# A change to a kernel

A Trainium2 kernel in Tile. Each change is traced through the code before it is run; then its result is given, and at the end why.

## The inputs

From the reference program:

~~~python
D_MODEL = 2048
BATCH = 1
SEQ = 256
DEPTH = 1
CHUNK = 64
Q_BLOCK = 128
SB_HEADS = 8
SB_HEAD_DIM = 128
D_SB = SB_HEADS * SB_HEAD_DIM
D_CONV = D_MODEL // 2
CONV_WIDTH = 31
D_FF = 4 * D_MODEL
EPS = 1e-6
IN_SPLITS = (D_SB, D_SB, D_SB, D_CONV, D_CONV, D_MODEL, D_MODEL)
D_IN = sum(IN_SPLITS)
MEM_LEN = 256
RMS_EPS = 1e-6
DN_HEAD_DIM = 128
DN_WIDTH = D_MODEL // 2
DN_HEADS = DN_WIDTH // DN_HEAD_DIM
DN_CONV = 4
DN_CHUNK = 64
RW_HEAD_DIM = 64
RW_WIDTH = D_MODEL - DN_WIDTH
RW_HEADS = RW_WIDTH // RW_HEAD_DIM
RW_DECAY_LORA = 64
RW_AAA_LORA = 64
RW_GATE_LORA = 128
RW_GN_EPS = 64e-5
DN_COLS = 4 * DN_WIDTH + 2 * DN_HEADS
RW_COLS = 3 * RW_WIDTH + RW_DECAY_LORA + RW_AAA_LORA + RW_GATE_LORA
IN_COLS = DN_COLS + RW_COLS
XA_HEADS = 4
XA_HEAD_DIM = 128
XA_WIDTH = XA_HEADS * XA_HEAD_DIM
FFN_HIDDEN = 4 * D_MODEL
_drawn_inputs = setup_inputs
def setup_inputs(seed=0):
    out = dict(first_inputs(seed))
    for name, value in second_inputs(seed + 1).items():
        if name != "x":
            out[name + "_2"] = value
    return out
def setup_inputs(seed=0):
    import zlib
    import numpy as np
    out = dict(_drawn_inputs(seed))
    spreads = {}
    factors = {'g_conv_ln': 3.865,
     'b_conv_ln': 4.654,
     'g_post_mix': 3.362,
     'g_pre_mlp': 3.772,
     'g_post_mlp': 4.06,
     'mix_norm_w_2': 4.854,
     'dn_norm_w_2': 64.0,
     'rw_w2_2': 64.0,
     'rw_a0_2': 5.393,
     'rw_a2_2': 5.964,
     'rw_k_k_2': 64.0,
     'rw_k_a_2': 8.0,
     'rw_ln_w_2': 175.908,
     'rw_ln_b_2': 200.0,
     'xa_norm_w_2': 42.911,
     'mem_norm_w_2': 43.053,
     'ffn_norm_w_2': 35.328,
     'final_norm_w_2': 21.082}
    for name, (base, spread) in spreads.items():
        noise = np.random.default_rng([zlib.crc32(name.encode()), seed]).standard_normal(out[name].shape)
        drawn = base * np.exp(spread * noise) if base else spread * noise
        out[name] = jnp.asarray(drawn.astype(out[name].dtype))
    for name, factor in factors.items():
        out[name] = (out[name] * factor).astype(out[name].dtype)
    return out
~~~

## The kernel

This version passes the check below. Parts that the changes do not touch are left out, as marked.

~~~python
from contextlib import ExitStack
import numpy as np
import concourse.bass as bass
import concourse.tile as tile
from concourse import mybir
F32 = mybir.dt.float32
F32R = mybir.dt.float32r
AF = mybir.ActivationFunctionType
ALU = mybir.AluOpType
AX = mybir.AxisListType
PSUM = bass.MemoryType.PSUM
T = 256
KT = 16
E_ = mybir.EngineType
_PV = {}
_PVN = [0]
def _pv(name, n):
    _PV[name] = _PVN[0]
    _PVN[0] += n
for _n, _c in [
    ("g_pre_mix", 16), ("b_in", 72), ("w_dw", 31 * 8), ("b_dw", 8), ("g_conv_ln", 8), ("b_conv_ln", 8),
    ("g_post_mix", 16), ("g_pre_mlp", 16), ("g_post_mlp", 16), ("mix_norm", 16), ("dn_conv", 4 * 24),
# ... lines 23 to 27 left out
_CS = {}
_CSN = [0]
# ... lines 30 to 41 left out
    c0 = np.zeros((128, _CSN[0]), np.float32)
    c0[:, 0:128] = j == t
    c0[:, 128:256] = 1.0
    c1 = np.zeros((128, _C1N), np.float32)
# ... lines 46 to 65 left out
MMC = 0.1088
MAN = {E_.PE}
PE_ENG = E_.PE
KAPPA = float(np.exp(-0.5))
class Flow:
    def __init__(self, tc, off):
        self.tc, self.off = tc, off
        self.clock = 0.0
        self.chains = []
        self.ev = {(n, -1) for n in ("rwa", "rwb", "rws", "dna")} | {("rws", -2), ("dna", -2)}
    def add(self, gen, lat):
        self.chains.append([self.clock + lat, None, gen])
    def run(self, fill):
        blocked = None
        while self.chains or fill:
            live = [c for c in self.chains if c[1] is None or c[1] in self.ev]
            c = next((c for c in live if c[0] <= self.clock), None)
            if c is None and fill and (blocked is None or blocked in self.ev):
                try:
                    blocked = next(fill)
                except StopIteration:
                    fill = None
                continue
            c = c or min(live, key=lambda c: c[0])
            self.clock = max(self.clock, c[0])
            try:
                with self.tc.high_priority(self.off) if self.off else ExitStack():
                    r = next(c[2])
                c[1] = r if isinstance(r, tuple) else None
                if c[1] is None:
                    c[0] = self.clock + r
            except StopIteration:
                self.chains.remove(c)
class Counted:
    def __init__(self, eng, flow):
        self.eng, self.flow = eng, flow
    def matmul(self, ps, a, b, **k):
        n = b.free_size() if hasattr(b, "free_size") else int(np.prod(b.shape[1:]))
        self.flow.clock += max(n, 128) / 600.0
        return self.eng.matmul(ps, a, b, **k)
    def transpose(self, *a):
        self.flow.clock += 0.109
        return self.eng.transpose(*a)
class Builder:
    def __init__(self, tc, d):
        self.tc, self.nc, self.d = tc, tc.nc, d
        self.te = self.nc.tensor
        self.LU, self.LV, self.EC, self.UN, self.OFF, self.LB, self.LS, self.WA, self.RA, self.LD, self.LG, self.L = 2.0, 2.0, 3, 2, 0, 10.0, 1.4, 5, 2, 2.5, 16.0, 1.6
        self.ERW, self.EDN = self.nc.gpsimd, self.nc.vector
    def col(self, name, i=0):
        c = _PV[name] + i
        return self.pv[:, c:c + 1]
    def raw(self, src, i):
        r = self.wp.tile([128, 1024], F32, tag="raw", name="raw", bufs=self.b_raw)
        self.nc.sync.dma_start(r, src[:, i * 1024:i * 1024 + 1024])
        return r
    def wsplit(self, raw, j):
        nc = self.nc
        hi = self.wp.tile([128, 512], F32R, tag="hi", name="hi", bufs=self.b_hi)
        lo = self.wp.tile([128, 512], F32R, tag="lo", name="lo", bufs=self.b_hi)
        r = raw[:, j * 512:j * 512 + 512]
        nc.scalar.copy(hi, r)
        nc.vector.tensor_tensor(lo, r, hi[:].bitcast(F32), ALU.subtract)
        return hi, lo
    def load(self, src):
        w = []
        for i in range(2):
            raw = self.raw(src, i)
            w += [self.wsplit(raw, j) for j in range(2)]
        return w
    def mm3(self, ps, w, j, act, first, last):
        hi, lo = w[j // 4]
        j %= 4
        s = slice(j * 128, j * 128 + 128)
        nc = self.nc
        nc.tensor.matmul(ps, hi[:, s], act[:, 0], start=first, stop=False)
        nc.tensor.matmul(ps, hi[:, s], act[:, 1], start=False, stop=False)
        nc.tensor.matmul(ps, lo[:, s], act[:, 0], start=False, stop=last)
    def pmm(self):
        self.mmn += 1
        return self.pp.tile([128, T], F32, tag=self.mmt[self.mmn % len(self.mmt)], name="mm", bufs=2)
    def psm(self, n, tag=None):
        return self.pp.tile([128, n], F32, tag=tag or self.pst, name="sm", bufs=2)
    def proj(self, src, acts):
        w = self.load(src)
        ps = self.pmm()
        n = len(acts)
        for k in range(n):
            self.mm3(ps, w, k, acts[k], k == 0, k == n - 1)
        return ps
    def group(self, srcs, acts, first=None):
        pss = [self.pmm() for _ in srcs]
        n = len(acts)
        for i in range(2):
            raws = first if first and i == 0 else [self.raw(src, i) for src in srcs]
            for j in range(2):
                for c, ps in enumerate(pss):
                    w = [self.wsplit(raws[c], j)]
                    for k in range(4):
                        a = (i * 2 + j) * 4 + k
                        self.mm3(ps, w, k, acts[a], a == 0, a == n - 1)
        return pss
    def act(self, name="act"):
        return self.ap_.tile([128, 2, T], F32R, tag="act", name=name)
    def xtile(self, i):
        return self.per.tile([128, T], F32, tag=f"x{i}", name=f"x{i}")
    otile = xtile
    def xatile(self, i):
        return self.xp.tile([128, 2, T], F32R, tag=f"xa{i}", name=f"xa{i}")
    def norm(self, gname):
        self.xa, self.nacc = [], self.new_acc("nacc")
        self.ngain = gname
    def norm_step(self, i, pool=False):
        self.xa.append(self.split_gain(self.x[i], self.col(self.ngain, i), self.xatile(i)))
        self.sq_acc(self.nacc, self.x[i], i, pool=pool)
    def norm_end(self):
        self.rs = self.rstd(self.nacc, 2048.0, 1e-6, "rs")
    def split(self, src, a=None):
        a = a or self.act()
        self.nc.scalar.copy(a[:, 0], src)
        self.nc.vector.tensor_tensor(a[:, 1], src, a[:, 0].bitcast(F32), ALU.subtract)
        return a
    def split_gain(self, src, g, a=None):
        a = a or self.act()
        self.nc.scalar.activation(a[:, 0], src, AF.Copy, scale=g)
        self.nc.vector.scalar_tensor_tensor(a[:, 1], src, g, a[:, 0].bitcast(F32), ALU.mult, ALU.subtract)
        return a
    def tmp(self, tag="t", bufs=None):
        tag, bufs = self.alias.get(tag, (tag, bufs or 1))
        return self.tp.tile([128, T], F32, tag=tag, name=tag, bufs=bufs)
    def new_acc(self, tag="acc"):
        return [self.tmp(f"{tag}{i}") for i in range(2)]
    def sq_acc(self, acc, src, i, last=15, pool=False):
        nc = self.nc
        a = acc[i % 2]
        if i < 2:
            nc.scalar.activation(a, src, AF.Square)
            return
        s = self.tmp("sq", 2)
        if pool and i % 2:
            nc.gpsimd.tensor_tensor(s, src, src, ALU.mult)
        else:
            nc.scalar.activation(s, src, AF.Square)
        if i == last:
            acc.append(s)
        else:
            (nc.gpsimd if i % 2 else nc.vector).tensor_tensor(a, a, s, ALU.add)
    def rstd(self, *a):
        self.te = self.nc.tensor
        for _ in self.rstd_steps(*a):
            pass
        return self.rout
    def rstd_steps(self, acc, n, eps, tag):
        nc, te = self.nc, self.te
        c = self.tp.tile([128, 3, 2], F32, tag="rc", name="rc", bufs=2)
        m, y, z = c[:, 0], c[:, 1], c[:, 2]
        ps = self.psm(4)
        na = len(acc)
        for i in range(2):
            for j in range(na):
                te.matmul(ps[:, i:i + 1], acc[j][:, i * 128:i * 128 + 128], self.ones[:, 0:1], start=j == 0, stop=j == na - 1)
        nc.vector.tensor_scalar(m, ps[:, 0:2], 1.0 / n, eps, ALU.mult, ALU.add)
        nc.scalar.activation(y, m, AF.Ln)
        nc.scalar.activation(y, y, AF.Exp, scale=-0.5)
        nc.vector.tensor_tensor(z, y, y, ALU.mult)
        nc.vector.scalar_tensor_tensor(z, z, -0.5, m, ALU.mult, ALU.mult)
        nc.vector.scalar_tensor_tensor(y, z, 1.5, y, ALU.add, ALU.mult)
        yield 3.0
        pb = self.psm(T)
        for i in range(2):
            te.matmul(pb[:, i * 128:i * 128 + 128], y[:, i:i + 1].to_broadcast([128, 128]), self.ident, start=True, stop=True)
        r = self.rp.tile([128, T], F32, tag=tag, name=tag)
        nc.scalar.copy(r, pb)
        self.rout = r
    def sigm(self, out, x):
        nc = self.nc
        nc.scalar.activation(out, x, AF.Abs)
        nc.scalar.activation(out, out, AF.Exp, scale=-1.0)
        nc.scalar.activation(out, out, AF.Ln, bias=1.0)
        nc.vector.scalar_tensor_tensor(out, x, 0.0, out, ALU.min, ALU.subtract)
        nc.scalar.activation(out, out, AF.Exp)
    def ln_exp_tables(self, after):
        with self.tc.issue_after(after.ins):
            self.nc.scalar.preload_act_table_set("natural_log_exp_and_others")
    def vmul(self, a, b, tag="t"):
        t = self.tmp(tag)
        self.nc.vector.tensor_tensor(t, a, b, ALU.mult)
        return t
    def run(self):
        tc, nc, d = self.tc, self.nc, self.d
        self.b_raw, self.b_hi = 4, 6
        self.alias = {}
        self.pst = "sd"
        self.mmt, self.mmn = MM6, 0
        with ExitStack() as es:
            pool = lambda **k: es.enter_context(tc.tile_pool(**k))
            self.per = per = pool(name="per", bufs=1)
            self.wp = pool(name="wp", bufs=2)
            self.rp = pool(name="rp", bufs=1)
            self.xp = pool(name="xp", bufs=1)
            self.pp = pool(name="pp", bufs=2, space=PSUM)
            self.dp = pool(name="dp", bufs=1, space=bass.MemoryType.DRAM)
            self.xs = [self.dp.tile([128, T], F32, name=f"xs{i}") for i in range(KT)]
            self.kv = [self.dp.tile([128, T], F32, name=f"kv{i}") for i in range(4)]
            self.x = [self.xtile(i) for i in range(KT)]
            self.pv = per.tile([128, _PVN[0]], F32, name="pv")
            cst = per.tile([128, _CSN[0]], F32, name="cst")
            self.ident, self.ones = cst[:, 0:128], cst[:, 128:256]
            nc.scalar.dma_start(self.pv, d["pv"])
            nc.scalar.dma_start(cst, d["c0"])
            nc.scalar.preload_act_table_set("natural_log_exp_and_others")
            with ExitStack() as s1:
                self.mix1(s1)
            with ExitStack() as s2:
                self.ffn1(s2)
            with ExitStack() as s3:
                self.mix2(s3)
            with ExitStack() as s4:
                self.xattn(s4)
            with ExitStack() as s5:
                self.ffn2(s5)
    def mem_prep(self):
        nc = self.nc
        first = not hasattr(self, "rm")
        acc = self.new_acc("mac") if first else None
        self.ma = []
        for i in range(KT):
            m = self.tmp("mem", 2)
            nc.sync.dma_start(m, self.d["mem"][i])
            self.ma.append(self.split_gain(m, self.col("mem_norm", i)))
            if first:
                self.sq_acc(acc, m, i)
            yield
        if first:
            self.rm = self.rstd(acc, 2048.0, 1e-6, "rm")
        yield
    def kfill(self, js):
        self.stream(self.d["xa_wk"][j] for j in js)
        for j in js:
            ps = yield from self.punits(self.ma)
            self.nc.sync.dma_start(self.kv[j], self.vmul(ps, self.rm, "mkv"))
    def res_norm(self, acc, ys, js):
        with self.tc.manual_schedule(engines={PE_ENG}):
            self.flow = Flow(self.tc, 0)
            self.te = Counted(self.nc.tensor, self.flow)
            self.flow.add(self.rstd_steps(acc, 2048.0, 1e-6, "rs"), 2.0)
            self.flow.run(self.kfill(js))
        self.res = (ys, self.rout)
    def stage(self, es, nact, ntmp=2):
        pool = lambda **k: es.enter_context(self.tc.tile_pool(**k))
        self.ap_ = pool(name="act", bufs=nact)
        self.tp = pool(name="tmp", bufs=ntmp)
        return pool
    def sumsq(self, tiles):
        acc = self.new_acc()
        for i, t in enumerate(tiles):
            self.sq_acc(acc, t, i, len(tiles) - 1)
        return acc
    def mix1(self, es):
        nc, d = self.nc, self.d
        pool = self.stage(es, 32, 1)
        c1 = pool(name="c1", bufs=1).tile([128, _C1N], F32, name="c1")
        nc.scalar.dma_start(c1, d["c1"])
        negmask, tri = c1[:, 0:384], c1[:, 384:512]
        cvu = pool(name="cvu", bufs=16)
        self.alias = {"pac0": ("acc0", 1), "pac1": ("acc1", 1), "cacc": ("acc0", 1), "mean": ("t2", 1), "mem": ("gt", 6), "mkv": ("k", 1), "nacc0": ("q", 1), "nacc1": ("v", 1)}
        win = lambda j: d["w_in"][j]
        B = lambda j: self.col("b_in", j)
        srcs, raws = [win(32), win(24), win(33), win(25)], []
        for c in range(4):
            raws.append(self.raw(srcs[c], 0))
            for k in range(4 * c, 4 * c + 4):
                nc.sync.dma_start(self.x[k], d["x"][k])
        self.norm("g_pre_mix")
        for i in range(KT):
            self.norm_step(i, True)
        xa = self.xa
        first = self.group(srcs, xa, raws)
        self.norm_end()
        rs = self.rs
        us = []
        for i in range(8):
# ... lines 348 to 352 left out
            u = cvu.tile([128, 30 + T], F32, tag="cvu", name="u")
# ... lines 354 to 360 left out
        for h in range(8):
# ... lines 362 to 376 left out
            z = self.tp.tile([128, 384], F32, tag="z", name="z")
            nc.vector.tensor_tensor(z, pz, negmask, ALU.add)
            e = self.tp.tile([128, 384], F32, tag="e", name="e")
# ... lines 380 to 398 left out
        def gate(i):
            g = []
            for base in (40, 56):
                t = self.tmp("gt", 6)
                nc.vector.tensor_tensor(t, self.proj(win(base + i), xa), rs, ALU.mult)
                self.last_sig = nc.scalar.activation(t, t, AF.Sigmoid, bias=B(base + i))
                g.append(t)
            gates[i] = g
# ... lines 407 to 409 left out
        for i in range(8):
            c = cvu.tile([128, 30 + T], F32, tag="cvu", name="cv")[:, 0:T]
# ... lines 412 to 429 left out
        nc.scalar.activation(mean, pm, AF.Copy, scale=1.0 / 1024)
# ... lines 431 to 442 left out
        def half(i, q, o):
            raw = self.raw(d["w_sc"][i], q)
            ps = self.pmm()
            for j in range(2):
                w = [self.wsplit(raw, j)]
                for k in range(4):
                    self.mm3(ps, w, k, o[j * 4 + k], j + k == 0, j * 4 + k == 7)
            return ps
# ... lines 451 to 462 left out
        ys = [cvu.tile([128, 30 + T], F32, tag="cvu", name="ys")[:, 0:T] for i in range(KT)]
        self.post(d["w_o"], mg, ys, "g_post_mix", self.mem_prep())
        self.boundary("g_pre_mlp")
    def post(self, w, acts, ys, gname, late):
        nc = self.nc
        acc = self.new_acc("pac")
        outs = self.group([w[i] for i in range(4)], acts)
        for i in range(KT):
            ps = outs[i] if i < 4 else self.proj(w[i], acts)
            nc.scalar.activation(ys[i], ps, AF.Copy, scale=self.col(gname, i))
            self.sq_acc(acc, ps, i)
            next(late, None)
        next(late, None)
        self.res_norm(acc, ys, range(2))
    def boundary(self, gname, hook=None):
        nc = self.nc
        ys, r = self.res
        self.norm(gname)
        with self.tc.manual_schedule(engines={E_.DVE, E_.Activation, E_.Pool}):
            for i in range(KT + 1):
                if i < KT:
                    (nc.gpsimd if i % 2 else nc.vector).tensor_tensor(ys[i], ys[i], r, ALU.mult)
                if i:
                    i -= 1
                    (nc.gpsimd if i % 2 else nc.vector).tensor_tensor(self.x[i], ys[i], self.x[i], ALU.add)
                    if hook:
                        hook(i)
                    self.norm_step(i)
        self.norm_end()
    def ffn(self, w1, w2, accumulate, late=None):
        nc = self.nc
        xa, rs = self.xa, self.rs
        def hidden(ps):
            u = self.tmp("u")
            nc.vector.scalar_tensor_tensor(u, ps, 0.0, rs, ALU.max, ALU.mult)
            nc.scalar.activation(u, u, AF.Square)
            return self.split(u)
        def up(j):
            return hidden(self.proj(w1[j], xa))
        cur = [hidden(p) for p in self.group([w1[j] for j in range(4)], xa)] + [up(j) for j in range(4, 8)]
        for g in range(8):
            nxt = [up(8 * (g + 1) + j) for j in range(2)] if g < 7 else []
            for jp in range(8):
                w = self.load(w2[g * 8 + jp])
                for o in range(2):
                    ps = self.pmm()
                    for k in range(8):
                        self.mm3(ps, w, o * 8 + k, cur[k], k == 0, k == 7)
                    accumulate(g, jp * 2 + o, ps)
                    if late and g == 7:
                        next(late)
            if g < 7:
                cur = nxt + [up(8 * (g + 1) + j) for j in range(2, 8)]
    def ffn1(self, es):
# ... lines 517 to 520 left out
        f = [fp.tile([128, T], F32, name=f"f{i}") for i in range(KT)]
        acc = self.new_acc("fac")
        def accumulate(g, i, ps):
            if g == 0:
                nc.scalar.copy(f[i], ps)
            else:
                nc.vector.tensor_tensor(f[i], f[i], ps, ALU.add)
            if g == 7:
                self.sq_acc(acc, f[i], i)
                nc.scalar.activation(f[i], f[i], AF.Copy, scale=self.col("g_post_mlp", i))
        self.ffn(self.d["w_up"], self.d["w_down"], accumulate, self.mem_prep())
        self.res_norm(acc, f, range(2, 4))
        self.boundary("mix_norm", lambda i: nc.sync.dma_start(self.xs[i], self.x[i]))
    def ffn2(self, es):
        nc = self.nc
        self.stage(es, 24)
        xg = es.enter_context(self.tc.tile_pool(name="xg", bufs=1))
        gs = [xg.tile([128, 2, T], F32, name=f"xg{i}") for i in range(8)]
        acc = self.new_acc("fac")
        def accumulate(g, i, ps):
            nc.vector.tensor_tensor(self.x[i], self.x[i], ps, ALU.add)
            if g == 7:
                self.sq_acc(acc, self.x[i], i)
                nc.scalar.activation(gs[i // 2][:, i % 2], self.x[i], AF.Copy, scale=self.col("final_norm", i))
        self.ffn(self.d["w1"], self.d["w2"], accumulate)
        self.rstd(acc, 2048.0, 1e-6, "rs")
        for i, t in enumerate(gs):
            p = i in (3, 7)
            (nc.gpsimd if p else nc.vector).tensor_tensor(t, t, self.rout[:].unsqueeze(1).to_broadcast([128, 2, T]), ALU.mult)
            (nc.sync if i % 2 else nc.scalar).dma_start(self.d["out"][2 * i:2 * i + 2].rearrange("i p t -> p i t"), t)
    def inverse(self, mt, n, nl, tg, P, eng, nx, pz):
        nc, te, c2 = self.nc, self.te, self.c2
        b16 = c2[:, _C2["b16"]]
        d16 = c2[:, _C2["d16"]]
        flat = lambda t, m: t[:].rearrange("p a b -> p (a b)") if m == 3 else t[:].rearrange("p a b c -> p (a b c)")
        tl = lambda shape, tag, **k: self.tp.tile([128] + shape, F32, tag=tg + tag, name=tg + tag, **k)
        dg = tl([n, 128], "b")
        nc.vector.tensor_tensor(dg, mt, b16.unsqueeze(1).to_broadcast([128, n, 128]), ALU.mult)
        uc = tl([n, 16], "u")
        nc.vector.tensor_reduce(uc, dg[:].rearrange("p n (g k) -> p n k g", k=16), AX.X, ALU.add)
        ub = tl([n, 16, 16], "ub")
        h = n // 2
        uds = []
        for q in range(2):
            ud = tl([h, 16, 16], "z", bufs=2)
            (nc.gpsimd if q else nc.vector).tensor_tensor(ud, uc[:, q * h:q * h + h].unsqueeze(2).to_broadcast([128, h, 16, 16]),
                                    d16.unsqueeze(1).unsqueeze(3).to_broadcast([128, h, 16, 16]), ALU.mult)
            uds.append(ud)
        yield self.LD
        for q in range(2):
            pu = self.psm(h * 256, P)
            te.matmul(pu, b16, flat(uds[q], 4), start=True, stop=True)
            uo = flat(ub, 4)[:, q * h * 256:(q + 1) * h * 256]
            if q:
                nc.vector.tensor_copy(uo, pu)
            else:
                nc.scalar.copy(uo, pu)
        pm = self.psm(n * 128, P)
        for c in range(n):
            te.transpose(pm[:, c * 128:c * 128 + 128], mt[:, c], self.ident)
        cm = tl([n, 128], "c")
        nc.scalar.copy(flat(cm, 3), pm)
        y = tl([n, 16], "y")
        nc.gpsimd.tensor_copy(y, d16.unsqueeze(1).to_broadcast([128, n, 16]))
        for j in range(15):
            m = 15 - j
            if j % self.EC == 0:
                yield self.LV if j else self.LU
            t = tl([n, 16], "t")
            eng.tensor_tensor(t[:, :, 0:m], y[:, :, j:j + 1].to_broadcast([128, n, m]), ub[:, :, j, j + 1:], ALU.mult)
            eng.tensor_tensor(y[:, :, j + 1:], y[:, :, j + 1:], t[:, :, 0:m], ALU.add)
        xt = tl([n, 128], "x", bufs=nx)
        nc.vector.tensor_tensor(xt[:].rearrange("p n (g k) -> p n g k", k=16), y[:].unsqueeze(2).to_broadcast([128, n, 8, 16]),
                                            b16.rearrange("p (g k) -> p g k", k=16).unsqueeze(1).to_broadcast([128, n, 8, 16]), ALU.mult)
        yield self.LV
        px = self.psm(n * 128, P)
        for c in range(n):
            te.transpose(px[:, c * 128:c * 128 + 128], xt[:, c], self.ident)
        x = tl([n, 128], "z", bufs=2)
        nc.scalar.copy(flat(x, 3), px)
        for l in range(nl):
            b = 16 << l
            sel = lambda t, h: t[:].rearrange("p n (g h k) -> p n g h k", h=2, k=b)[:, :, :, h, :]
            cmp = lambda t: t[:].rearrange("p (n g k) -> p n g k", n=n, k=b)
            mask = c2[:, _C2["lev"]][:, l * 64:l * 64 + 64].rearrange("p (g k) -> p g k", k=b)
            p1 = self.psm(n * 64, P)
            for c in range(n):
                te.matmul(p1[:, c * 64:c * 64 + 64], cm[:, c], sel(xt, 1)[:, c], start=True, stop=True)
            pf = pz[l] if l < nl - 1 else tl([n, 128], "b")
            nc.vector.tensor_tensor(sel(pf, 1), cmp(p1), mask.unsqueeze(1).to_broadcast([128, n, 64 // b, b]), ALU.mult)
            yield self.L
            p2 = self.psm(n * 64, P)
            for c in range(n):
                te.matmul(p2[:, c * 64:c * 64 + 64], x[:, c], sel(pf, 1)[:, c], start=True, stop=True)
# ... lines 615 to 621 left out
        return xt
    def rnorm(self, ps, scale, eps, tag):
        nc = self.nc
        r = self.tmp(tag)
        nc.scalar.activation(r, ps, AF.Ln, bias=eps, scale=scale)
        nc.scalar.activation(r, r, AF.Exp, scale=-0.5)
        return r
    def shift(self, ps, mu, out, rs):
        nc = self.nc
        p = self.tp.tile([128, T + 1], F32, tag="sp", name="sp")
        nc.gpsimd.memset(p[:, 0:1], 0.0)
        nc.vector.tensor_tensor(p[:, 1:], ps, rs, ALU.mult)
        dd = self.tmp("sd")
        nc.gpsimd.tensor_tensor(dd, p[:, 0:T], p[:, 1:], ALU.subtract)
        nc.vector.scalar_tensor_tensor(out, dd, mu, p[:, 1:], ALU.mult, ALU.add)
    def halves(self, bd, fn):
        for h in range(2):
            s = slice(h * 64, h * 64 + 64)
            fn(bd[s, :, h, :], s)
    @staticmethod
    def c4(ap):
        return ap.rearrange("p (c s) -> p c s", c=4)
    def mix2(self, es):
# ... lines 645 to 647 left out
        cp = pool(name="c2", bufs=1)
        self.c2 = c2 = cp.tile([128, _C2W[0]], F32, name="c2")
        nc.scalar.dma_start(c2, d["c2"])
        xa, rs = self.xa, self.rs
        self.omk = cp.tile([128, 1, 8], F32, name="omk")
        pvs = lambda n: self.pv[:, _PV[n]:_PV[n] + 8]
        nc.vector.tensor_scalar(self.omk[:, 0], pvs("rw_k_a"), -1.0, 1.0, ALU.mult, ALU.add)
        self.bd = bd = {}
        for nm in ("b", "k", "v", "a0", "a1", "m0", "m1"):
            t = cp.tile([128, 4, 2, 2, 64] if nm[0] == "m" else [128, 4, 2, 64], F32, name=f"bd{nm}")
# ... lines 658 to 660 left out
        for n, l in ((4, 0), (2, 0), (2, 1)):
            t = cp.tile([128, n, 128], F32, name=f"pz{n}{l}")
# ... lines 663 to 666 left out
        with ExitStack() as ms:
# ... lines 668 to 672 left out
            self.lw = lw = cp.tile([128, T], F32, name="lw")
            self.shift(pl, self.col("rw_mu", 24), lw, rs)
            self.ln_exp_tables(nc.scalar.activation(lw[0:64], lw[0:64], AF.Tanh))
            self.sg = sg = cp.tile([128, T], F32, name="sg")
# ... lines 677 to 690 left out
        for i in range(KT):
            ps = outs[i] if i < 4 else self.proj(d["w_out"][i], acts)
            nc.vector.tensor_tensor(self.x[i], self.x[i], ps, ALU.add)
    def stream(self, srcs):
        self.wsrc, self.wq, self.wraw, self.wpos = list(srcs), [], [], 0
    def ahead(self, n):
        while len(self.wq) < min(n, 4 * len(self.wsrc)):
            q = len(self.wq)
            while len(self.wraw) < min(q // 2 + self.RA, 2 * len(self.wsrc)):
                r = len(self.wraw)
                self.wraw.append(self.raw(self.wsrc[r // 2], r % 2))
            self.wq.append(self.wsplit(self.wraw[q // 2], q % 2))
    def punits(self, acts):
        ps = self.pmm()
        n = len(acts)
        for k in range(n):
            if k % 4 == 0:
                self.ahead(self.wpos + self.WA)
                self.wpos += 1
            self.mm3(ps, [self.wq[self.wpos - 1]], k % 4, acts[k], k == 0, k == n - 1)
            self.flow.clock += 3 * MMC
            if k % self.UN == self.UN - 1:
                yield None
        return ps
    def fill(self, win, xa, rs, pd, cp):
        nc, fl = self.nc, self.flow
        fl.add(self.dn_gates(pd, rs, cp), 0.0)
# ... lines 718 to 744 left out
    def rwkv(self, i, k, r, v):
        nc, te, c2, lw, sg, bd, fl = self.nc, self.te, self.c2, self.lw, self.sg, self.bd, self.flow
        c4 = self.c4
        bda, mb = bd[f"a{i % 2}"], bd[f"m{i % 2}"]
        blk = c2[:, _C2["blk"]]
        g2 = self.tp.tile([128, 128], F32, tag="g2", name="g2", bufs=2)
        nc.sync.dma_start(g2, self.d["g2"][i])
        wa = self.tp.tile([128, 128], F32, tag="wa", name="wa", bufs=2)
# ... lines 753 to 759 left out
        nc.scalar.activation(zx, pw, AF.Identity, bias=self.col("rw_w0", i))
# ... lines 761 to 763 left out
        fx = self.tp.tile([128, 4], F32, tag="fx", name="fx", bufs=2)
        nc.vector.tensor_copy(fx, c4(cs[:])[:, :, 31])
        dd = self.tmp("dd")
        nc.vector.tensor_tensor(c4(dd[:]), c4(cs[:]), fx[:].unsqueeze(2).to_broadcast([128, 4, 64]), ALU.subtract)
        a = self.tmp("ra")
        zx = self.tmp("cs")
        nc.scalar.activation(zx, pa, AF.Identity, bias=self.col("rw_a0", i))
        self.sigm(a, zx)
        kk = self.tmp("kk")
        nc.scalar.activation(kk, k, AF.Square, scale=self.col("rw_k_k", i))
        yield 2.0
        pn = self.psm(T, "sa")
        te.matmul(pn, blk, kk, start=True, stop=True)
        nc.vector.tensor_tensor(fx[:, 0:3], fx[:, 1:4], c4(dd[:])[:, 0:3, 63], ALU.add)
        nc.scalar.activation(fx[:, 0:3], fx[:, 0:3], AF.Exp, scale=-KAPPA)
        nc.gpsimd.tensor_tensor(sig, dd, sig, ALU.subtract)
        nc.scalar.activation(sig, sig, AF.Exp, scale=-KAPPA)
        em = self.tmp("em")
        nc.scalar.activation(em, dd, AF.Exp, scale=KAPPA)
        nc.scalar.activation(dd, dd, AF.Exp, scale=-KAPPA)
        e0, e1 = sig, dd
        rn = self.tmp("cs")
        nc.vector.tensor_scalar(rn, pn, 1e-24, None, ALU.max)
        nc.scalar.activation(rn, rn, AF.Ln)
        nc.scalar.activation(rn, rn, AF.Exp, scale=-0.5)
        nc.vector.scalar_tensor_tensor(kk, k, self.col("rw_k_k", i), rn, ALU.mult, ALU.mult)
        yield ("rwb", i - 1)
        yield ("rws", i - 2)
        ar = self.tp.tile([128, 4, 2, 64], F32, tag="ar", name="ar", bufs=2)
        nc.vector.scalar_tensor_tensor(ar[:, :, 0], c4(kk[:]), -1.0, c4(e0[:]), ALU.mult, ALU.mult)
        nc.vector.tensor_tensor(ar[:, :, 1], c4(r[:]), c4(e1[:]), ALU.mult)
        nc.vector.tensor_tensor(kk, kk, a, ALU.mult)
        nc.scalar.activation(a, a, AF.Identity, bias=self.omk[:, 0, i:i + 1], scale=self.col("rw_k_a", i))
        kf = a
        nc.vector.tensor_tensor(kf, kf, k, ALU.mult)
        self.halves(bd["b"], lambda o, s: nc.vector.tensor_tensor(o, c4(kk[s]), c4(em[s]), ALU.mult))
        self.halves(bd["k"], lambda o, s: nc.gpsimd.tensor_tensor(o, c4(kf[s]), c4(em[s]), ALU.mult))
        self.halves(bd["v"], lambda o, s: nc.scalar.copy(o, c4(v[s])))
        self.halves(bda, lambda o, s: nc.scalar.copy(o, ar[s, :, 0]))
        nc.gpsimd.tensor_tensor(k, r, kf, ALU.mult)
        nc.scalar.activation(k, k, AF.Copy, scale=self.col("rw_r_k", i))
        yield self.LB
        two = lambda t, c: t[:, c].rearrange("p h s -> p (h s)")
        mr = self.tp.tile([128, 4, 2, 64], F32, tag="mr", name="mr", bufs=2)
        rwm = c2[:, _C2["rwmask"]]
        for q in range(2):
            pmx = self.psm(512, "sm")
            cc = slice(2 * q, 2 * q + 2)
            for c in range(2):
                arc = ar[:, 2 * q + c].rearrange("p a s -> p (a s)")
# ... lines 814 to 825 left out
        te.matmul(pb, blk, k, start=True, stop=True)
# ... lines 827 to 830 left out
        for nm, n in (("v", 4), ("b", 3), ("k", 3)):
# ... lines 832 to 834 left out
            tk[nm] = self.tp.tile([128, n, 128], F32, tag=f"tk{nm}", name=f"tk{nm}", bufs=2)
            nc.scalar.copy(tk[nm], ptr[:].rearrange("p (n s) -> p n s", n=n))
        xt = yield from self.inverse(mbt[:, :, 0], 4, 2, "ir", "sm", self.ERW, 2, self.pz[4])
# ... lines 838 to 840 left out
        S = None
        for c in range(4):
# ... lines 843 to 846 left out
            rh = self.tp.tile([128, 128], F32, tag="rh", name="rh", bufs=2)
# ... lines 848 to 851 left out
            sa = self.tp.tile([128, 128], F32, tag="sa", name="sa", bufs=2)
            nc.vector.tensor_copy(sa, psa)
            yield self.LS
            if c < 3:
# ... lines 856 to 858 left out
                S2 = self.tp.tile([128, 128], F32, tag="S", name="S", bufs=2)
# ... lines 860 to 870 left out
            S = S2
# ... lines 872 to 874 left out
        te.matmul(pm, blk, y, start=True, stop=True)
        nc.vector.scalar_tensor_tensor(y, pm, -1.0 / 64, y, ALU.mult, ALU.add)
        sq = self.tmp("yq")
# ... lines 878 to 880 left out
        te.matmul(pvv, blk, sq, start=True, stop=True)
        rn = self.rnorm(pvv, 1.0 / 64, self.col("epsgn"), "yr")
        nc.vector.tensor_tensor(y, y, rn, ALU.mult)
        nc.scalar.activation(y, y, AF.Identity, bias=self.col("rw_ln_b", i), scale=self.col("rw_ln_w", i))
        nc.gpsimd.tensor_tensor(y, y, bon, ALU.add)
        pg = self.psm(T, "sa")
        te.matmul(pg, g2, sg, start=True, stop=True)
        nc.vector.tensor_tensor(y, y, pg, ALU.mult)
        self.orw[i] = y
    def dn_gates(self, ps, rs, cp):
        nc = self.nc
        G = cp.tile([64, T], F32, name="G")
# ... lines 893 to 900 left out
        nc.scalar.activation(e, e, AF.Exp, scale=-1.0)
        nc.scalar.activation(e, e, AF.Ln, bias=1.0)
        nc.vector.scalar_tensor_tensor(e, x, 0.0, e, ALU.max, ALU.add)
        ea = cp.tile([8, 1], F32, name="ea")
# ... lines 905 to 913 left out
        gc = cp.tile([128, 4, 2, 8], F32, name="gc")
        pv = pt[:].rearrange("p (i x) -> p i x", i=2)
# ... lines 916 to 922 left out
    def dconv(self, h, j, ps, rs):
        nc = self.nc
        p = self.tp.tile([128, T + 3], F32, tag="dp", name="dp")
# ... lines 926 to 936 left out
    def deltanet(self, h, q, k, v):
        nc, te, c2, fl = self.nc, self.te, self.c2, self.flow
        yield ("dn", h - 1)
        kq = self.tp.tile([128, 2, 2, 128], F32, tag="kq", name="kq")
        v2 = lambda t: t.rearrange("p (c s) -> p c s", c=2)
        for n_, (src, sc) in enumerate(((k, 1.0), (q, 128.0 ** -0.5))):
# ... lines 943 to 954 left out
        for n_, src in enumerate((v[:, 0:128], v[:, 128:256], kq[:, 0, 0])):
            te.transpose(ptr[:, n_ * 128:n_ * 128 + 128], src, self.ident)
        tk = self.tp.tile([128, 3, 128], F32, tag="dtk", name="dtk")
# ... lines 958 to 960 left out
        D = self.tp.tile([128, 2, 2, 128], F32, tag="D", name="D")
# ... lines 962 to 968 left out
        mt = self.tp.tile([128, 2, 128], F32, tag="dm", name="dm")
        at = self.tp.tile([128, 2, 128], F32, tag="dat", name="dat")
# ... lines 971 to 976 left out
        xt = yield from self.inverse(mt[:], 2, 3, "id", "sd", self.EDN, 1, self.pz[2])
        dl = D[:, 1, 0, 127:128]
        o = self.otile(8 + h)
        t128 = lambda tag, **kw: self.tp.tile([128, 128], F32, tag=tag, name=tag, **kw)
        for c in range(2):
# ... lines 982 to 994 left out
            if c == 0:
# ... lines 996 to 1000 left out
                S = t128("dS")
# ... lines 1002 to 1013 left out
        sq = self.tmp("dsq")
        nc.scalar.activation(sq, o, AF.Square)
        pn = self.psm(T, "sd")
        te.matmul(pn, self.ones, sq, start=True, stop=True)
# ... lines 1018 to 1021 left out
    def xattn(self, es):
# ... lines 1023 to 1027 left out
        for j in range(4):
            t = mp.tile([128, T], F32, name=f"kv{j}")
# ... lines 1030 to 1037 left out
        self.vs = [mp.tile([128, T], F32, name=f"vs{j}") for j in range(4)]
# ... lines 1039 to 1062 left out
    def heads(self):
        yield from self.rstd_steps(self.nacc, 2048.0, 1e-6, "rs")
        for h in range(4):
            self.flow.add(self.head(h, self.vmul(self.pq[h], self.rout, f"q{h}")), 2.0 + 4 * h)
    def vfill(self):
        self.stream(self.d["xa_wv"][j] for j in range(4))
        for j in range(4):
            ps = yield from self.punits(self.ma)
            self.flow.add(self.vtrans(j, self.vmul(ps, self.rm, "mkv")), 1.5)
    def vtrans(self, j, t):
        pt = self.psm(T, "sa")
        for i in range(2):
            self.te.transpose(pt[:, i * 128:i * 128 + 128], t[:, i * 128:i * 128 + 128], self.ident)
        self.nc.scalar.copy(self.vs[j], pt)
        self.flow.ev.add(("v", j))
        return
        yield
    def head(self, h, q):
        nc, te = self.nc, self.te
        sc = 128.0 ** -0.5
        es = []
        for i in range(2):
            p = self.psm(T, "sm")
            te.matmul(p, q[:, i * 128:i * 128 + 128], self.ks[h], start=True, stop=True)
            mx = self.tp.tile([128, 4], F32, tag="mx", name="mx", bufs=8)
# ... lines 1088 to 1099 left out
        pr = self.tp.tile([128, 512], F32, tag="pr", name="pr", bufs=4)
# ... lines 1101 to 1107 left out
def _tiles(w, kt, outs):
    K, N = w.shape
    g = K // (128 * kt)
    a = w.reshape(g, kt, 128, N // (128 * outs), outs, 128)
    return np.ascontiguousarray(a.transpose(0, 3, 2, 4, 1, 5)).reshape(-1, 128, outs * kt * 128)
def _cols(v):
    return v.reshape(-1, 128).T
def _host(inp):
    f = {k: np.asarray(v)[0] if k != "final_norm_w_2" else np.asarray(v) for k, v in inp.items()}
    xt = lambda a: np.ascontiguousarray(a.T).reshape(KT, 128, T)
# ... lines 1118 to 1125 left out
    R = 4112
    parts = [w[:, R + 3072:R + 3200], w[:, R + 3200:R + 3328], w[:, 4096:4104], z(24), w[:, 4104:4112], z(88)]
# ... lines 1128 to 1143 left out
    pv = np.zeros((128, _PVN[0]), np.float32)
    def put(name, a):
        a = a.reshape(-1)
        n = -(-a.size // 128)
        b = np.zeros(n * 128, np.float32)
        b[:a.size] = a
        pv[:, _PV[name]:_PV[name] + n] = _cols(b)
# ... lines 1151 to 1162 left out
def kernel_body(tc, d):
    Builder(tc, d).run()
def kernel(**inputs):
    import concourse.bacc as _bacc
    from concourse.bass_utils import run_bass_kernel_spmd as _run
    arrays = {f"in_{k}": v for k, v in _host(inputs).items()}
    nc = _bacc.Bacc("TRN2", target_bir_lowering=False, num_devices=1)
    d = {k[3:]: nc.dram_tensor(k, v.shape, F32, kind="ExternalInput").ap() for k, v in arrays.items()}
    d["out"] = nc.dram_tensor("out_0", (KT, 128, T), F32, kind="ExternalOutput").ap()
    with tile.TileContext(nc, schedule_with_timeline_sim=True) as tc:
        kernel_body(tc, d)
    r = _run(nc, [arrays], core_ids=[0])
    o = r.results[0]["out_0"]
    return np.ascontiguousarray(o.reshape(2048, T).T)[None]
~~~

## The check

Each version is built for the chip and then run in the instruction-level simulator with its race detector on. The run must end, and the outputs must be finite and agree with the reference within bounds. A version can fail by a data race, a semaphore race, a deadlock, NaN or inf, wrong values, a read of memory that it has not written, or a refusal by the build. The simulator fills memory that was never written with NaN and refuses most reads of bytes that still belong to an earlier tile. Tile gives a tile its slot at its first write; tiles of one tag take their slots in the order in which the code first writes them, while other ready work may be reordered; a deadlock over slots is found when the kernel is built. The race detector takes semaphore waits and drains, with what follows from them, as order. Queue order serves between TensorE's matmuls and transposes, except in the row-tile case below; on another engine it does not order a compute instruction's write after an earlier compute instruction's read, whatever the distance. It also counts as data races, when nothing orders them, two engines on one PSUM bank and 32-partition quadrant, reads included; two matmuls from different row tiles of one tiling mode into one bank and quadrant; and two Pool instructions in which different Q7 cores both read or both write the same 16 partitions, the cores being counted from each operand's start partition. A wait on an engine's compute instruction covers its earlier compute instructions. Most reads of SBUF or PSUM bytes last written under another tensor's name are refused, padding included.

## Change 1, to the kernel above

~~~diff
--- before.py
+++ after.py
@@ -110,7 +110,7 @@
     def __init__(self, tc, d):
         self.tc, self.nc, self.d = tc, tc.nc, d
         self.te = self.nc.tensor
-        self.LU, self.LV, self.EC, self.UN, self.OFF, self.LB, self.LS, self.WA, self.RA, self.LD, self.LG, self.L = 2.0, 2.0, 3, 2, 0, 10.0, 1.4, 5, 2, 2.5, 16.0, 1.6
+        self.LU, self.LV, self.EC, self.UN, self.OFF, self.LB, self.LS, self.WA, self.RA, self.LD, self.LG, self.L, self.LR = 2.0, 2.0, 3, 2, 0, 10.0, 1.4, 5, 2, 2.5, 16.0, 1.6, 4.0
         self.ERW, self.EDN = self.nc.gpsimd, self.nc.vector
     def col(self, name, i=0):
         c = _PV[name] + i
@@ -195,19 +195,20 @@
         return self.tp.tile([128, T], F32, tag=tag, name=tag, bufs=bufs)
     def new_acc(self, tag="acc"):
         return [self.tmp(f"{tag}{i}") for i in range(2)]
-    def sq_acc(self, acc, src, i, last=15, pool=False):
+    def sq_acc(self, acc, src, i, last=15, pool=False, tag="sq"):
         nc = self.nc
         a = acc[i % 2]
         if i < 2:
             nc.scalar.activation(a, src, AF.Square)
             return
-        s = self.tmp("sq", 2)
+        s = self.tmp(tag, 2)
         if pool and i % 2:
             nc.gpsimd.tensor_tensor(s, src, src, ALU.mult)
         else:
             nc.scalar.activation(s, src, AF.Square)
         if i == last:
-            acc.append(s)
+            nc.vector.tensor_tensor(acc[0], acc[0], acc[1], ALU.add)
+            acc[1] = s
         else:
             (nc.gpsimd if i % 2 else nc.vector).tensor_tensor(a, a, s, ALU.add)
     def rstd(self, *a):
@@ -271,8 +272,7 @@
             self.pv = per.tile([128, _PVN[0]], F32, name="pv")
             cst = per.tile([128, _CSN[0]], F32, name="cst")
             self.ident, self.ones = cst[:, 0:128], cst[:, 128:256]
-            nc.scalar.dma_start(self.pv, d["pv"])
-            nc.scalar.dma_start(cst, d["c0"])
+            self.cst = cst
             nc.scalar.preload_act_table_set("natural_log_exp_and_others")
             with ExitStack() as s1:
                 self.mix1(s1)
@@ -294,11 +294,16 @@
             nc.sync.dma_start(m, self.d["mem"][i])
             self.ma.append(self.split_gain(m, self.col("mem_norm", i)))
             if first:
-                self.sq_acc(acc, m, i)
+                self.sq_acc(acc, m, i, tag="cp")
             yield
-        if first:
-            self.rm = self.rstd(acc, 2048.0, 1e-6, "rm")
+        self.macc = acc
         yield
+    def rm_steps(self):
+        yield from self.rstd_steps(self.macc, 2048.0, 1e-6, "rm")
+        self.rm = self.rout
+    def r_steps(self, acc):
+        yield from self.rstd_steps(acc, 2048.0, 1e-6, "rs")
+        self.rs = self.rout
     def kfill(self, js):
         self.stream(self.d["xa_wk"][j] for j in js)
         for j in js:
@@ -308,9 +313,11 @@
         with self.tc.manual_schedule(engines={PE_ENG}):
             self.flow = Flow(self.tc, 0)
             self.te = Counted(self.nc.tensor, self.flow)
-            self.flow.add(self.rstd_steps(acc, 2048.0, 1e-6, "rs"), 2.0)
+            self.flow.add(self.r_steps(acc), self.LR)
+            if self.macc:
+                self.flow.add(self.rm_steps(), 0.5)
             self.flow.run(self.kfill(js))
-        self.res = (ys, self.rout)
+        self.res = (ys, self.rs)
     def stage(self, es, nact, ntmp=2):
         pool = lambda **k: es.enter_context(self.tc.tile_pool(**k))
         self.ap_ = pool(name="act", bufs=nact)
@@ -325,7 +332,6 @@
         nc, d = self.nc, self.d
         pool = self.stage(es, 32, 1)
         c1 = pool(name="c1", bufs=1).tile([128, _C1N], F32, name="c1")
-        nc.scalar.dma_start(c1, d["c1"])
         negmask, tri = c1[:, 0:384], c1[:, 384:512]
         cvu = pool(name="cvu", bufs=16)
         self.alias = {"pac0": ("acc0", 1), "pac1": ("acc1", 1), "cacc": ("acc0", 1), "mean": ("t2", 1), "mem": ("gt", 6), "mkv": ("k", 1), "nacc0": ("q", 1), "nacc1": ("v", 1)}
@@ -333,9 +339,19 @@
         B = lambda j: self.col("b_in", j)
         srcs, raws = [win(32), win(24), win(33), win(25)], []
         for c in range(4):
-            raws.append(self.raw(srcs[c], 0))
-            for k in range(4 * c, 4 * c + 4):
+            raws.append(self.wp.tile([128, 1024], F32, tag="raw", name="raw", bufs=self.b_raw))
+        nc.scalar.dma_start(self.pv, d["pv"])
+        for j in range(2):
+            for c in range(4):
+                s = slice(j * 512, j * 512 + 512)
+                nc.sync.dma_start(raws[c][:, s], srcs[c][:, s])
+                if c == 0:
+                    for k in range(8 * j, 8 * j + 4):
+                        nc.sync.dma_start(self.x[k], d["x"][k])
+            for k in range(8 * j + 4, 8 * j + 8):
                 nc.sync.dma_start(self.x[k], d["x"][k])
+        nc.scalar.dma_start(self.cst, d["c0"])
+        nc.scalar.dma_start(c1, d["c1"])
         self.norm("g_pre_mix")
         for i in range(KT):
             self.norm_step(i, True)
@@ -558,23 +574,25 @@
         nc.vector.tensor_tensor(dg, mt, b16.unsqueeze(1).to_broadcast([128, n, 128]), ALU.mult)
         uc = tl([n, 16], "u")
         nc.vector.tensor_reduce(uc, dg[:].rearrange("p n (g k) -> p n k g", k=16), AX.X, ALU.add)
-        ub = tl([n, 16, 16], "ub")
-        h = n // 2
-        uds = []
+        parts = []
         for q in range(2):
-            ud = tl([h, 16, 16], "z", bufs=2)
-            (nc.gpsimd if q else nc.vector).tensor_tensor(ud, uc[:, q * h:q * h + h].unsqueeze(2).to_broadcast([128, h, 16, 16]),
-                                    d16.unsqueeze(1).unsqueeze(3).to_broadcast([128, h, 16, 16]), ALU.mult)
-            uds.append(ud)
+            w = 16 - 8 * q
+            ud = tl([n, 8, w], f"z", bufs=2)
+            (nc.gpsimd if q else nc.vector).tensor_tensor(ud, uc[:, :, 8 * q:].unsqueeze(2).to_broadcast([128, n, 8, w]),
+                                    d16[:, 8 * q:8 * q + 8].unsqueeze(1).unsqueeze(3).to_broadcast([128, n, 8, w]), ALU.mult)
+            parts.append(ud)
         yield self.LD
+        ub = []
         for q in range(2):
-            pu = self.psm(h * 256, P)
-            te.matmul(pu, b16, flat(uds[q], 4), start=True, stop=True)
-            uo = flat(ub, 4)[:, q * h * 256:(q + 1) * h * 256]
+            w = 16 - 8 * q
+            pu = self.psm(n * 8 * w, P)
+            te.matmul(pu, b16, flat(parts[q], 4), start=True, stop=True)
+            u = tl([n, 8, w], f"ub{q}")
             if q:
-                nc.vector.tensor_copy(uo, pu)
+                nc.vector.tensor_copy(flat(u, 4), pu)
             else:
-                nc.scalar.copy(uo, pu)
+                nc.scalar.copy(flat(u, 4), pu)
+            ub.append(u)
         pm = self.psm(n * 128, P)
         for c in range(n):
             te.transpose(pm[:, c * 128:c * 128 + 128], mt[:, c], self.ident)
@@ -587,7 +605,7 @@
             if j % self.EC == 0:
                 yield self.LV if j else self.LU
             t = tl([n, 16], "t")
-            eng.tensor_tensor(t[:, :, 0:m], y[:, :, j:j + 1].to_broadcast([128, n, m]), ub[:, :, j, j + 1:], ALU.mult)
+            eng.tensor_tensor(t[:, :, 0:m], y[:, :, j:j + 1].to_broadcast([128, n, m]), ub[j // 8][:, :, j % 8, j % 8 + 1:], ALU.mult)
             eng.tensor_tensor(y[:, :, j + 1:], y[:, :, j + 1:], t[:, :, 0:m], ALU.add)
         xt = tl([n, 128], "x", bufs=nx)
         nc.vector.tensor_tensor(xt[:].rearrange("p n (g k) -> p n g k", k=16), y[:].unsqueeze(2).to_broadcast([128, n, 8, 16]),
@@ -802,7 +820,7 @@
         self.halves(bda, lambda o, s: nc.scalar.copy(o, ar[s, :, 0]))
         nc.gpsimd.tensor_tensor(k, r, kf, ALU.mult)
         nc.scalar.activation(k, k, AF.Copy, scale=self.col("rw_r_k", i))
-        yield self.LB
+        yield self.LB + (0 if i else 6.0)
         two = lambda t, c: t[:, c].rearrange("p h s -> p (h s)")
         mr = self.tp.tile([128, 4, 2, 64], F32, tag="mr", name="mr", bufs=2)
         rwm = c2[:, _C2["rwmask"]]
~~~

### Trace

1. Hunks in the diff's order.
- `__init__`: adds `self.LR = 4.0`; thirteen names, thirteen values.
- `sq_acc`: a `tag` parameter; at `i == last` it folds `acc[1]` into `acc[0]` and stores `s` in `acc[1]`, so the list keeps two entries.
- `run`: the loads of `pv` and `cst` leave; `self.cst` is kept.
- `mem_prep`: squares go to tag "cp"; the call of `rstd` is replaced by `self.macc = acc` after the loop.
- `rm_steps`, `r_steps` are new generators; `res_norm` adds both chains, `rm_steps` only `if self.macc`.
- `mix1`: raw tiles are loaded in halves, `x` tiles interleaved; `pv`, `c0`, `c1` are loaded here.
- `inverse`: `ub` becomes two tiles, rows 0-7 of width 16 and rows 8-15 of width 8.
- `rwkv`: the yield is 16.0 for head pair 0, otherwise 10.0.

2. `sq_acc`, last=15. At i=13 Pool adds into `acc[1]`; at i=14 DVE adds into `acc[0]`; at i=15 DVE runs `acc[0] + acc[1]`, all fp32 in SBUF, and Tile orders DVE behind the Pool write. `rstd_steps` then has na=2 and sums `acc[0]` and `s`: all sixteen squares once. Is an old third entry indexed somewhere? The printed lines use only `len(acc)`. The parts of `mix1` left out may call it; nothing printed shows an index 2. The sum holds.

3. Loads in `mix1`. For j=0: halves 0 of the four raws, x[0..3] after c=0, then x[4..7]. For j=1: halves 1, x[8..11], then x[12..15]. Each of sixteen x tiles is loaded once and each raw gets columns 0-511 and 512-1023. Four raws fill `b_raw = 4`. `pv` is issued before `norm_step` reads `self.col(...)`; `cst` and `c1` are issued before `norm_end` reads `self.ones` and before `negmask` is used. Each read has its writer earlier in program order.

4. `inverse` shapes, n=4. q=0: ud is [4,8,16], 512 fp32, a whole 2 KiB bank; q=1: [4,8,8], 256. For n=2: 256 and 128. The "z" tag stays at n*128 floats as before (h*256 with h=n/2). Indices: j=0 reads `ub[0][:, :, 0, 1:]`, width 15 = m; j=7 reads row 7 from 8, width 8 = m; j=8 reads `ub[1]` row 0 from local 1, meaning column 9, width 7 = m; j=14 reads row 6 from 7, width 1 = m. The `uc[:, :, 8:]` slice makes local column k mean column 8+k, matching. Copies out of PSUM are on ACT and DVE; Pool touches only SBUF. Space falls from n*256 to n*192 floats. Values are the same.

5. First pass of `mem_prep`, in `post`. The loop calls `next(late, None)` sixteen times and once more after it. The generator yields sixteen times in its loop; the seventeenth call passes `self.macc = acc` and stops at the last yield. So `self.macc` is a two-entry list. `res_norm` adds `rm_steps` at 0.5 and `r_steps` at 4.0. `rm_steps` resumes at about 3.5; the first `punits` of `kfill` costs 16*3*0.1088 = 5.2, and `self.rm` is first read after it. So `self.rm` exists by then. The order in mix1 works. Tag "cp" may exist in lines left out; with two slots, each `s` is consumed before the next but one.

6. Second pass of `mem_prep`, in `ffn1` through `self.ffn(..., self.mem_prep())`. At its first `next`, `hasattr(self, "rm")` is true, so `acc = None`. The intent is that `self.macc = None` and `if self.macc:` is then false. Is that assignment reached? The calls are `if late and g == 7: next(late)` inside `for o in range(2)` inside `for jp in range(8)`: 16 calls. Call 1 stops at the yield of i=0, call 2 at i=1, call 16 at the yield of i=15. No seventeenth call follows; `ffn` returns and the generator is dropped, which does not run the code behind the yield. `self.ma` is complete, all the old code needed here, but `self.macc = acc` is not executed.

7. Consequence in `self.res_norm(acc, f, range(2, 4))`. `self.macc` is still the list of mix1: the tile of tag "mac0" and a tile of tag "cp", both from `self.tp` of `mix1`, a pool opened on `s1`. That stack closed when `with ExitStack() as s1` ended. `ffn1` has opened its own pools on `s2`. The lines left out in `ffn1` belong to the earlier code, which had no `macc`, and the diff does not touch them, so they cannot clear it. `if self.macc:` is true and `rm_steps` issues `te.matmul(..., acc[j][:, ...], self.ones ...)` on tiles of a closed pool.

8. What does that read meet? A tile's release depends on every accessor of the tile. These matmuls are accessors, so the mix1 tmp tiles cannot be released before them. The matmuls sit under `manual_schedule(engines={PE_ENG})` in `res_norm`, after all of `self.ffn`'s matmuls in ffn1, and depend on work of ffn1 having run. The ffn1 pools are opened where the mix1 pools were closed and wait for that space. Then ffn1's tiles wait for the release, the release waits for the late matmul, and that matmul waits behind ffn1's work. That is a cycle over slots, found at the build. If instead the closed pool's bytes are handed over regardless, ffn1's tiles overwrite them and the read is refused as another tile's data. A direct refusal of the late access by the builder is also conceivable. The Trainium skill does not say how a closed pool's tile is treated; all three are failures.

9. `rm` in `self.rp`, one buffer: the second `rm_steps` writes a new tile after the kfill readers of mix1's tile, and later reads use the new `self.rm`. No extra cycle arises there.

10. `rwkv`: the yield only changes the order in which `Flow` emits chains; events still gate "rwb" and "rws". Whether the interleaving of left-out chains remains workable cannot be read, and no printed line breaks.

11. Weighing. The arithmetic of `inverse`, `sq_acc` and the load order hold. The stale `self.macc` is certain on every schedule, because the call count is fixed at 16 against 17. The forecast is failure, most likely a deadlock over slots at the build as the release of mix1's tiles waits on a matmul inside ffn1; a refused stale read is the next candidate.

Verdict before the run: it deadlocks (chance of passing: 5 in 100).

### Result

The version deadlocked.

~~~text
DeadlockException: Deadlock detected!
Tile mm_9603 (needed by I-9604, InstMatmult from kernel.py::141) is waiting for a slot of tag 'mm' (without tag= or offset=, a tile's tag is its name) of pool 'pp' (bufs=2); all of that tag's slots are held by mm_9133, mm_9136.
Tile mm_9678 (needed by I-9679, InstMatmult from kernel.py::141) is waiting for a slot of tag 'sa' of pool 'pp' (bufs=2); all of that tag's slots are held by mm_9134, mm_9453.
Tile hi_9670 (needed by I-9672, InstTensorCopy from kernel.py::127) is waiting for a slot of tag 'hi' (without tag= or offset=, a tile's tag is its name) of pool 'wp' (bufs=6); all of that tag's slots are held by hi_9585, hi_9589, hi_9595, hi_9599, hi_9660, hi_9664.
Tile raw_9818 (needed by I-9819, InstDMACopy from kernel.py::120) is waiting for a slot of tag 'raw' (without tag= or offset=, a tile's tag is its name) of pool 'wp' (bufs=4); all of that tag's slots are held by raw_9668, raw_9733, raw_9743, raw_9808.
If the tiles on a line above must be live at the same time, raise bufs= for their tag or give some of them another tag.
  line 1190, in kernel: with tile.TileContext(nc, schedule_with_timeline_sim=True) as tc:
~~~

## Trying a fix

Steps 6 to 8 found this. The holders mm_9133, mm_9134 and mm_9136 belong to the `group` in `ffn1`, and mm_9453 to `up(4)`; mm_9603 and mm_9678 are `up(6)` and `up(7)`. `self.macc` must become None at the first `next` of `mem_prep`, before `res_norm`.

~~~diff
--- before.py
+++ after.py
@@ -289,4 +289,5 @@
         first = not hasattr(self, "rm")
         acc = self.new_acc("mac") if first else None
+        self.macc = acc
         self.ma = []
         for i in range(KT):
@@ -297,5 +298,4 @@
                 self.sq_acc(acc, m, i, tag="cp")
             yield
-        self.macc = acc
         yield
     def rm_steps(self):
~~~

The list is bound before any yield. In `post` it is the object that `sq_acc` changes in place, complete after sixteen calls; in `ffn1` it is None from the first call, so no matmul reads a tile of the closed pool. No tile or space is added. The remaining risk is what the deadlock may have hidden: left-out users of tag "cp" or of the two-entry list, and the later code of `inverse`. Chance of passing: 84 in 100.

The patched version passed the check.

The pass confirms that with `macc` None in `ffn1` the build finds an order; it shows nothing of the closed pool's space, and the patched version was not run on a chip. The patch cures the fault and gives up no part of the change. The try's "must become None at the first `next`" is too strong: None before `if self.macc:` suffices, so clearing it at the end of `res_norm` would serve too.

## Why change 1 failed

A generator runs only as far as it is resumed; that is Python's rule, and the sixteen calls are in the code. That a tile's release depends on every accessor is Tile's rule. The message reports the slots that filled up; the rest of the cycle is read from the code. Before the change `ffn` made the same sixteen calls, but there was no `macc`: the code behind the sixteenth `yield` was needed in `post` alone, where a seventeenth call computed `rm`.

On a chip. The build stops while the instructions are being ordered, so no program exists and nothing reaches a chip.

The trace in hindsight. Step 6 decided it, by counting 16 calls against 17; steps 7 and 8 carried it to the release cycle, and the result settles which of step 8's three failures occurs: a deadlock, no stale read. Step 5 is false in "`rm_steps` resumes at about 3.5": one fill unit (0.65) and four matmuls (0.85) bring the clock to 1.51, so it is due at 4.51 and runs at about 4.97, after `r_steps` has started; five of eight units are done, so `rm` still precedes its reader. Steps 2, 5, 7 and 10 lean on left-out lines, and step 8 on a guess about closed pools. The patched version keeps what steps 2 to 4 describe and passes.

To carry over. When an assignment stands behind a `yield` of a generator, count every caller's resumptions; if one caller stops short, trace what later code does with the stale attribute, and which old tiles such a use keeps from release past their pool's closing.
